# A change to a kernel

A Trainium2 kernel in Tile. Each change is traced through the code before it is run; then its result is given, and at the end why.

## The inputs

From the reference program:

~~~python
D_MODEL = 1024
BATCH = 1
SEQ = 1024
DEPTH = 1
HEAD_DIM = D_MODEL // 16
CONV_HEADS = 6
POOL_GROUPS = 4
SGU_HEADS = 6
CONV_W = CONV_HEADS * HEAD_DIM
POOL_W = POOL_GROUPS * HEAD_DIM
SGU_W = SGU_HEADS * HEAD_DIM
D_MIX = CONV_W + POOL_W + SGU_W
D_IN = 3 * CONV_W + POOL_W + 2 * SGU_W
CONV_K = 3
POOL_WINDOWS = (2, 4, 8, 16)
CHUNK = 128
N_EXPERTS = 32
N_GROUPS = 4
EXPERTS_PER_GROUP = N_EXPERTS // N_GROUPS
TOP_K = 2
D_FF = D_MODEL // 2
ROW_BLOCK = 128
ADA_CHUNKS = 6
DEEPNORM_ALPHA = (2 * DEPTH) ** 0.25
DEEPNORM_BETA = (8 * DEPTH) ** -0.25
LN_EPS = 1e-5
kernel_name = "hybrid_conv_pool_sgu_grouped_moe_deepnorm"
_drawn_inputs = setup_inputs
def setup_inputs(seed: int = 0) -> dict:
    key = jax.random.key(seed)
    ks = jax.random.split(key, 24)
    f32 = jnp.float32
    nrm = lambda k, shape, sc: jax.random.normal(k, shape, f32) * sc
    L, D = DEPTH, D_MODEL
    return {
        "x": nrm(ks[0], (BATCH, SEQ, D), 1.0),
        "c": nrm(ks[1], (BATCH, D), 1.0),
        "w_ada": nrm(ks[2], (L, D, ADA_CHUNKS * D), 0.5 * D ** -0.5),
        "b_ada": nrm(ks[3], (L, ADA_CHUNKS * D), 0.01),
        "w_in": nrm(ks[4], (L, D, D_IN), D ** -0.5),
        "conv_w": nrm(ks[5], (L, CONV_K, CONV_W), CONV_K ** -0.5),
        "conv_b": nrm(ks[6], (L, CONV_W), 0.01),
        "pool_w": nrm(ks[7], (L, POOL_GROUPS, HEAD_DIM, HEAD_DIM), HEAD_DIM ** -0.5),
        "pool_scale": 1.0 + nrm(ks[8], (L, POOL_W), 0.1),
        "sgu_ln_g": 1.0 + nrm(ks[9], (L, SGU_W), 0.01),
        "sgu_ln_b": nrm(ks[10], (L, SGU_W), 0.01),
        "sgu_w": nrm(ks[11], (L, SGU_HEADS, CHUNK, CHUNK), CHUNK ** -0.5),
        "sgu_b": 1.0 + nrm(ks[12], (L, SGU_HEADS, CHUNK), 0.01),
        "w_out": nrm(ks[13], (L, D_MIX, D), DEEPNORM_BETA * D_MIX ** -0.5),
        "ln1_g": 1.0 + nrm(ks[14], (L, D), 0.01),
        "ln1_b": nrm(ks[15], (L, D), 0.01),
        "w_router": nrm(ks[16], (D, N_EXPERTS), D ** -0.5),
        "b_router": nrm(ks[17], (N_EXPERTS,), 0.01),
        "w_gate": nrm(ks[18], (L, N_EXPERTS, D, D_FF), D ** -0.5),
        "w_up": nrm(ks[19], (L, N_EXPERTS, D, D_FF), D ** -0.5),
        "w_down": nrm(ks[20], (L, N_EXPERTS, D_FF, D), DEEPNORM_BETA * D_FF ** -0.5),
        "ln2_g": 1.0 + nrm(ks[21], (L, D), 0.01),
        "ln2_b": nrm(ks[22], (L, D), 0.01),
    }
def setup_inputs(seed=0):
    import zlib
    import numpy as np
    out = dict(_drawn_inputs(seed))
    spreads = {}
    factors = {'b_ada': 3.76,
     'conv_b': 23.793,
     'pool_scale': 6.601,
     'sgu_ln_g': 23.529,
     'sgu_ln_b': 37.513,
     'sgu_b': 25.058,
     'ln1_g': 4.267,
     'ln1_b': 4.443,
     'b_router': 5.821,
     'ln2_g': 170.983,
     'ln2_b': 172.814}
    for name, (base, spread) in spreads.items():
        noise = np.random.default_rng([zlib.crc32(name.encode()), seed]).standard_normal(out[name].shape)
        drawn = base * np.exp(spread * noise) if base else spread * noise
        out[name] = __import__('jax').numpy.asarray(drawn.astype(out[name].dtype))
    for name, factor in factors.items():
        out[name] = (out[name] * factor).astype(out[name].dtype)
    return out
~~~

## The kernel

This version passes the check below. Parts that the changes do not touch are left out, as marked.

~~~python
from contextlib import ExitStack
import concourse.bass as bass
import concourse.tile as tile
from concourse import mybir
from concourse._compat import with_exitstack
F32 = mybir.dt.float32
F32R = mybir.dt.float32r
BF = mybir.dt.bfloat16
I32 = mybir.dt.int32
U32 = mybir.dt.uint32
AF = mybir.ActivationFunctionType
OP = mybir.AluOpType
AX = mybir.AxisListType
PSUM = bass.MemoryType.PSUM
DRAM = bass.MemoryType.DRAM
P = 128
D = 1024
S = 1024
NT = S // P
KD = D // P
HD = 64
CW = 6 * HD
PW = 4 * HD
SW = 6 * HD
WINS = (2, 4, 8, 16)
NE = 32
NG = 4
EPG = NE // NG
FF = 512
KF = FF // P
ALPHA = 2.0 ** 0.25
EPS = 1e-5
NOTOK = 1 << 16
@with_exitstack
def hybrid_trunk(ctx: ExitStack, tc: tile.TileContext, x, c, w_ada, b_ada, w_in, conv_w, conv_b,
                 pool_w, pool_scale, sgu_ln_g, sgu_ln_b, sgu_w, sgu_b, w_out, ln1_g, ln1_b,
                 w_router, b_router, w_gate, w_up, w_down, ln2_g, ln2_b, out, dbg=None):
# ... lines 38 to 40 left out
    w_ada, b_ada, w_in, conv_w, conv_b = w_ada[0], b_ada[0], w_in[0], conv_w[0], conv_b[0]
    pool_w, pool_scale, sgu_w, sgu_b = pool_w[0], pool_scale[0], sgu_w[0], sgu_b[0]
    w_out, w_gate, w_up, w_down = w_out[0], w_gate[0], w_up[0], w_down[0]
    const = ctx.enter_context(tc.tile_pool(name="const", bufs=1))
    s8 = ctx.enter_context(tc.tile_pool(name="s8", bufs=8))
    rp = ctx.enter_context(tc.tile_pool(name="rp", bufs=9))
    qp = ctx.enter_context(tc.tile_pool(name="qp", bufs=12))
    sm = ctx.enter_context(tc.tile_pool(name="sm", bufs=2))
    zps = ctx.enter_context(tc.tile_pool(name="zps", bufs=3, space=PSUM))
    tps = ctx.enter_context(tc.tile_pool(name="tps", bufs=2, space=PSUM))
    dram = ctx.enter_context(tc.tile_pool(name="dram", bufs=1, space=DRAM))
    ctx.enter_context(tc.manual_schedule())
    def s8t(shape, name):
        return s8.tile(shape, F32R, tag="s8", name=name)
    def rt(shape, name, dt=F32):
        return rp.tile(shape, dt, tag="r", name=name)
    def qt(shape, name, dt=F32):
        return qp.tile(shape, dt, tag="q", name=name)
    def small(shape, name, dt=F32, bufs=2):
        return sm.tile(shape, dt, name=name, tag=name, bufs=bufs)
    def zp(name):
        return zps.tile([P, 2, 512], F32, tag="z", name=name)
    def tp(name):
        return tps.tile([P, 512], F32, tag="t", name=name)
    def bcast(v, n, parts=P, off=0):
        return bass.AP(tensor=v.tensor, offset=v.offset + off, ap=[[0, parts], [1, n]])
    rows = qt([22, P], "rows")
    nc.scalar.dma_start(rows[0:8], c.rearrange("o (k p) -> (o k) p", p=P))
    nc.scalar.dma_start(rows[8:17], conv_w.rearrange("j (b p) -> (j b) p", p=P))
    nc.scalar.dma_start(rows[17:20], conv_b.rearrange("(b p) -> b p", p=P))
    nc.scalar.dma_start(rows[20:22], pool_scale.rearrange("(b p) -> b p", p=P))
    jp = qt([P, P], "jp", I32)
# ... lines 73 to 79 stand in the diff
    ones = const.tile([P, P], F32, name="ones")
    nc.vector.memset(ones, 1.0)
    ones_b = const.tile([P, P], BF, name="ones_b")
    nc.vector.memset(ones_b, 1.0)
    tid = const.tile([P, NT], I32, name="tid")
    nc.gpsimd.iota(tid, pattern=[[P, NT]], base=0, channel_multiplier=1)
    eid = const.tile([P, NE], F32, name="eid")
    nc.gpsimd.iota(eid, pattern=[[1, NE]], base=0, channel_multiplier=0,
                   allow_small_or_imprecise_dtypes=True)
    gkey = const.tile([P, NG], F32, name="gkey")
    nc.gpsimd.iota(gkey, pattern=[[-1, NG]], base=NG, channel_multiplier=0,
                   allow_small_or_imprecise_dtypes=True)
    rcnt = const.tile([P, 2, 16], F32, name="rcnt")
    cnt = qt([P, 16], "cnt")
    nc.gpsimd.iota(cnt, pattern=[[1, 16]], base=1, channel_multiplier=0,
                   allow_small_or_imprecise_dtypes=True)
    for g, win in enumerate(WINS):
# ... lines 97 to 128 stand in the diff
    nc.vector.tensor_copy(par, pt_ps[:, :22])
# ... lines 130 to 161 stand in the diff
        def row(self, i):
            ps = zp("ada_ps")
            for h in range(2):
                nc.tensor.matmul(ps[:, h], ones, self.acc[:, i * D + h * 512:i * D + (h + 1) * 512],
# ... lines 166 to 179 stand in the diff
        return w
    def split_in(w):
        wh = qt([P, KD, P], "w_hi", F32R)
        nc.scalar.activation(wh, w, AF.Copy)
        wl = qt([P, KD, P], "w_lo", F32R)
        nc.vector.tensor_sub(wl, w, wh.bitcast(F32))
        return wh, wl
    G0, C0, X0, P0, U0, V0 = 0, CW, 2 * CW, 3 * CW, 3 * CW + PW, 3 * CW + PW + SW
    order = [("gc", 0, C0), ("gc", 1, C0 + P), ("gc", 2, C0 + 2 * P),
             ("xc", 0, X0), ("xc", 1, X0 + P), ("xc", 2, X0 + 2 * P),
             ("p", 0, P0), ("p", 1, P0 + P),
# ... lines 191 to 241 stand in the diff
            nc.vector.scalar_tensor_tensor(acc[:, lag:], pr[:, :S - lag], par[:, q:q + 1], acc[:, lag:],
                                           op0=OP.mult, op1=OP.add)
    def pool(b, ps):
        p0 = qt([P, S], "pool0")
        nc.scalar.activation(p0, ps, AF.Copy)
        means = qt([P, S], "poolm")
        cur, width = p0, 1
        while width < WINS[2 * b + 1]:
            nxt = qt([P, S], "poolw")
            nc.vector.tensor_add(nxt[:, width:], cur[:, width:], cur[:, :S - width])
            nc.scalar.activation(nxt[:, :width], cur[:, :width], AF.Copy)
            cur, width = nxt, 2 * width
            for g in (2 * b, 2 * b + 1):
                if WINS[g] == width:
                    sl = slice(HD * (g % 2), HD * (g % 2) + HD)
                    nc.vector.scalar_tensor_tensor(means[sl], cur[sl], 1.0 / width, p0[sl],
                                                   op0=OP.mult, op1=OP.subtract)
                    nc.vector.tensor_mul(means[sl, :width], cur[sl, :width], rcnt[sl, b, :width])
                    nc.vector.tensor_sub(means[sl, :width], means[sl, :width], p0[sl, :width])
        pool_in[b] = means
    def pool_mix(b):
# ... lines 263 to 287 stand in the diff
            for h in range(2):
# ... lines 289 to 298 stand in the diff
        later["ln1"] = ln1 = rt([P, 2, D], "ln1")
        nc.gpsimd.dma_start(ln1[:, 0], bcast(ln1_g[0], D))
        nc.gpsimd.dma_start(ln1[:, 1], bcast(ln1_b[0], D))
        later["mod"] = rt([P, 2, D], "mod")
        for j in (1, 2):
            a = Ada(j)
            for k in range(KD):
                w = a.load(k)
                a.add(k, w)
                if k < KD - 1:
                    yield
            if j == 1:
                later["g1"] = qt([P, D], "g1row")
                nc.scalar.activation(later["g1"], a.row(0), AF.Copy)
                nc.scalar.activation(later["mod"][:, 1], a.row(1), AF.Copy)
            else:
                ps = a.row(0)
                mod = later["mod"]
                nc.vector.scalar_tensor_tensor(mod[:, 0], ps, 1.0, ln1[:, 0], op0=OP.add, op1=OP.mult)
                t = qt([P, D], "t_b2")
                nc.vector.scalar_tensor_tensor(t, ps, 1.0, ln1[:, 1], op0=OP.add, op1=OP.mult)
                nc.vector.tensor_add(mod[:, 1], mod[:, 1], t)
                nc.scalar.activation(g2row, a.row(1), AF.Copy)
                nc.scalar.activation(ln1, ln1, AF.Copy, scale=ALPHA)
# ... lines 323 to 338 stand in the diff
        elif kind == "xc":
            conv(b, flat(ps))
        elif kind == "p":
            pool(b, flat(ps))
        elif kind == "v":
# ... lines 344 to 376 stand in the diff
        nc.sync.dma_start(xres[i], x[2 * i * P:(2 * i + 2) * P].rearrange("(a p) d -> p a d", p=P))
    blocks = list(range(NE))
    blocks.insert(4, NE)
    NBK = len(blocks)
    chunks = []
    for n in range(NBK + 1):
        if n < NBK:
            chunks += [(w_gate, blocks[n], 0), (w_up, blocks[n], 0), (w_gate, blocks[n], 1), (w_up, blocks[n], 1)]
        if n:
            chunks += [(w_down, blocks[n - 1], 0), (w_down, blocks[n - 1], 1)]
    loaded = []
    over = {}
    def any_chunk(w, h):
        t = rt([P, 2048], "w_raw")
        a = w.shape[1] // P // 2
        nc.gpsimd.indirect_dma_start(
            out=t, out_offset=None, in_=w.rearrange("e (p h a) n -> (e p h) (a n)", p=P, h=2, a=a),
            in_offset=bass.IndirectOffsetOnAxis(ap=over["w"][:, h:h + 1], axis=0))
        return t
    def load_chunk():
# ... lines 397 to 400 left out
        if e == NE:
            loaded.append(any_chunk(w, h))
            return
        t = rt([P, 2048], "w_raw")
        nc.sync.dma_start(t, w[e].rearrange("(p a) n -> p (a n)", p=P)[:, h * 2048:(h + 1) * 2048])
        loaded.append(t)
    def split_tile(w):
        wh = s8t([P, 2048], "wh")
        nc.scalar.activation(wh, w, AF.Copy)
        wl = s8t([P, 2048], "wl")
        nc.vector.tensor_sub(wl, w, wh.bitcast(F32))
        return wh, wl
# ... lines 413 to 446 stand in the diff
        nc.scalar.activation(xn, z, AF.Identity, scale=rs, bias=nb_)
        mod, ln1 = later["mod"], later["ln1"]
        nc.vector.tensor_mul(z, xn, mod[:, 0])
        h = qt([P, KD, P], "h2")
        nc.vector.tensor_add(h.rearrange("q k p -> q p k"), z.rearrange("q (p k) -> q p k", k=KD),
                             mod[:, 1].rearrange("q (p k) -> q p k", k=KD))
        hrows[t] = h
        nc.gpsimd.dma_start(hrow[t * P:(t + 1) * P], h.rearrange("q k p -> q (k p)"))
        nc.gpsimd.tensor_tensor(xn, xn, ln1[:, 0], op=OP.mult)
        nc.gpsimd.tensor_tensor(xn, xn, ln1[:, 1], op=OP.add)
# ... lines 457 to 466 stand in the diff
            ps = tp("h2t_ps")
# ... lines 468 to 478 stand in the diff
        pr = small([P, NE], "r_p")
        nc.scalar.activation(pr, lg, AF.Exp, bias=m[:, 1:2], accum_out=m[:, 2:3])
        nc.vector.reciprocal(m[:, 3:4], m[:, 2:3])
        nc.vector.tensor_scalar(pr, pr, m[:, 3:4], None, op0=OP.mult)
        top = small([P, NG, 8], "r_top")
        for g in range(NG):
            nc.vector.max(top[:, g], pr[:, g * EPG:(g + 1) * EPG])
        gs = small([P, NG], "r_gs")
        nc.vector.tensor_add(gs, top[:, :, 0], top[:, :, 1])
        gm = small([P, 2], "r_gm")
        nc.vector.tensor_reduce(gm[:, 0:1], gs, axis=AX.X, op=OP.max)
        nc.vector.scalar_tensor_tensor(gs, gs, gm[:, 0:1], gkey, op0=OP.is_equal, op1=OP.mult)
        nc.vector.tensor_reduce(gm[:, 1:2], gs, axis=AX.X, op=OP.max)
        nc.vector.tensor_scalar(gs, gs, gm[:, 1:2], None, op0=OP.is_equal)
        nc.vector.tensor_scalar(gs, gs, 1.0, 2.0, op0=OP.subtract, op1=OP.mult)
        pv = pr.rearrange("p (g e) -> p g e", g=NG)
        nc.vector.tensor_add(pv, pv, gs[:, :, None].to_broadcast([P, NG, EPG]))
        v8 = small([P, 8], "r_v8")
        nc.vector.max(v8, pr)
        i8 = small([P, 8], "r_i8", U32)
        nc.vector.max_index(i8, v8, pr)
        ef = small([P, 2], "r_ef")
        nc.vector.tensor_copy(ef, i8[:, 0:2])
        oh = small([P, 2, NE], "r_oh")
        for j in range(2):
            nc.vector.tensor_scalar(oh[:, j], eid, ef[:, j:j + 1], None, op0=OP.is_equal)
        mask = small([P, NE], "r_mask", BF)
        nc.vector.tensor_add(mask, oh[:, 0], oh[:, 1])
        pay = small([P, 2, 2], "r_pay", I32, bufs=3)
        nc.vector.tensor_copy(pay[:, :, 0], tid[:, t:t + 1].to_broadcast([P, 2]))
        sw = small([P, 2], "r_sw")
        nc.vector.tensor_add(sw[:, 0:1], v8[:, 0:1], v8[:, 1:2])
        nc.vector.reciprocal(sw[:, 1:2], sw[:, 0:1])
        nc.vector.tensor_scalar(pay.bitcast(F32)[:, :, 1], v8[:, 0:2], sw[:, 1:2], None, op0=OP.mult)
        picks[t] = oh, mask, pay
    def route_b(t):
        oh, mask, pay = picks.pop(t)
        ps = tp("pos_ps")[:, :NE]
        nc.tensor.matmul(ps, before, mask, start=True, stop=t == 0)
        if t:
            nc.tensor.matmul(ps, ones_b, seen, start=False, stop=True)
        nc.vector.tensor_add(seen, seen, mask)
        dst = small([P, NE], "r_dst", bufs=1)
        nc.vector.scalar_tensor_tensor(dst, ps, float(NE), eid, op0=OP.mult, op1=OP.add)
        scr = small([P, NE], "r_scr", bufs=1)
        df = small([P, 2], "r_df")
        for j in range(2):
            nc.vector.scalar_tensor_tensor(scr, dst, 1.0, oh[:, j], op0=OP.mult, op1=OP.mult,
                                           accum_out=df[:, j:j + 1])
        di = small([P, 2], "r_di", I32)
        nc.vector.tensor_copy(di, df)
        for j in range(2):
            nc.gpsimd.memset(spacer, 0.0)
            st = nc.gpsimd.indirect_dma_start(
                out=table, out_offset=bass.IndirectOffsetOnAxis(ap=di[:, j:j + 1], axis=0),
                in_=pay[:, j], in_offset=None)
# ... lines 535 to 559 stand in the diff
    trips = const.tile([P, NE], F32, name="trips")
    trip_i = const.tile([P, 2], I32, name="trip_i")
    rowbase = const.tile([P, 3], F32, name="rowbase")
    nc.gpsimd.iota(rowbase[:, 0:2], pattern=[[1, 2]], base=0, channel_multiplier=2,
                   allow_small_or_imprecise_dtypes=True)
    nc.gpsimd.iota(rowbase[:, 2:3], pattern=[[0, 1]], base=0, channel_multiplier=NE,
                   allow_small_or_imprecise_dtypes=True)
    def count_over():
        ps = tp("cnt_ps")[:, :NE]
        nc.tensor.matmul(ps, ones_b, seen, start=True, stop=True)
        nc.vector.tensor_scalar(left[:, 0], ps, float(-P), None, op0=OP.add)
        nc.vector.memset(left[:, 1], 1.0)
        nc.vector.tensor_scalar(trips, left[:, 0], 0.0, None, op0=OP.is_gt)
        for m in range(1, S // P - 1):
            nc.vector.scalar_tensor_tensor(trips, left[:, 0], float(m * P), trips, op0=OP.is_gt, op1=OP.add)
        tot = small([P, 1], "o_tot")
        nc.vector.tensor_reduce(tot, trips, axis=AX.X, op=OP.add)
        nc.vector.tensor_scalar(trip_i[:, 0:1], tot, -1.0, 0.0, op0=OP.add, op1=OP.max)
    def next_over():
        v8 = small([P, 8], "o_v8")
        nc.vector.max(v8, left[:, 0])
        i8 = small([P, 8], "o_i8", U32)
        nc.vector.max_index(i8, v8, left[:, 0])
        ef = small([P, 2], "o_ef")
        nc.vector.tensor_copy(ef[:, 0:1], i8[:, 0:1])
        oh = small([P, NE], "o_oh")
        nc.vector.tensor_scalar(oh, eid, ef[:, 0:1], None, op0=OP.is_equal)
        scr = small([P, NE], "o_scr")
        nc.vector.scalar_tensor_tensor(scr, left[:, 1], 1.0, oh, op0=OP.mult, op1=OP.mult, accum_out=ef[:, 1:2])
        nc.vector.scalar_tensor_tensor(left[:, 0], oh, float(-P), left[:, 0], op0=OP.mult, op1=OP.add)
        nc.vector.tensor_add(left[:, 1], left[:, 1], oh)
        at = small([P, 3], "o_at")
        nc.vector.tensor_scalar(at[:, 0:1], ef[:, 0:1], float(2 * P), None, op0=OP.mult)
        wi = small([P, 2], "o_wi", I32)
        nc.vector.tensor_scalar(wi, rowbase[:, 0:2], at[:, 0:1], None, op0=OP.add)
        nc.vector.scalar_tensor_tensor(at[:, 1:2], ef[:, 1:2], float(P * NE), ef[:, 0:1], op0=OP.mult, op1=OP.add)
        ti = small([P, 1], "o_ti", I32)
        nc.vector.tensor_add(ti, at[:, 1:2], rowbase[:, 2:3])
        tb = small([P, 2], "o_tb", I32)
        nc.gpsimd.indirect_dma_start(out=tb, out_offset=None, in_=table,
                                     in_offset=bass.IndirectOffsetOnAxis(ap=ti, axis=0))
        over["w"], over["t"] = wi, tb
    count_over()
    next_over()
    xg = [qt([P, D], f"xg{i}") for i in range(3)]
    for g in xg:
        nc.gpsimd.memset(g, 0.0)
    bound = S - 1
    def slots(n):
        e = blocks[n]
        return over["t"] if e == NE else tab[:, e]
    def gather(idx, dst):
        nc.gpsimd.indirect_dma_start(
            out=dst, out_offset=None, in_=hrow, in_offset=bass.IndirectOffsetOnAxis(ap=idx, axis=0),
            bounds_check=bound, oob_is_err=False)
    xs, hs, wsp = {}, {}, {}
    def turn_part(e, src, g):
        if g == 0:
            xs[e] = qt([P, KD, P], "x_hi", F32R), qt([P, KD, P], "x_lo", F32R)
        hi, lo = xs[e]
        ps = tp("xg_ps")
        for j in range(4):
            nc.tensor.transpose(ps[:, j * P:(j + 1) * P], src[:, (4 * g + j) * P:(4 * g + j + 1) * P], ident)
        o = hi[:, 4 * g:4 * g + 4].rearrange("p a b -> p (a b)")
        nc.scalar.activation(o, ps, AF.Copy)
        nc.vector.tensor_sub(lo[:, 4 * g:4 * g + 4].rearrange("p a b -> p (a b)"), ps, o.bitcast(F32))
    def gate_up_part(e, ps, k, m, part):
        hi, lo = xs[e]
        wh, wl = part
        for k in range(k, k + 4):
            o = slice((k % 4) * 512, (k % 4 + 1) * 512)
            nc.tensor.matmul(ps[:, m], hi[:, k], wh[:, o], start=k == 0, stop=False)
            nc.tensor.matmul(ps[:, m], hi[:, k], wl[:, o], start=False, stop=False)
            nc.tensor.matmul(ps[:, m], lo[:, k], wh[:, o], start=False, stop=k == KD - 1)
    GU_ORDER = ((0, 0), (0, 1), (4, 0), (4, 1))
    def swiglu(e, ps):
        gh = qt([P, 2, FF], "m_gh")
# ... lines 637 to 641 left out
    def turn_h(e):
        h = hs.pop(e)
        ps = tp("mh_ps")
        for j in range(KF):
            nc.tensor.transpose(ps[:, j * P:(j + 1) * P], h[:, j], ident)
        hl_ = qt([P, 2, KF, P], "m_hl", F32R)
        hi, lo = hl_[:, 0], hl_[:, 1]
        nc.scalar.activation(hi.rearrange("p a b -> p (a b)"), ps, AF.Copy)
        nc.vector.tensor_sub(lo.rearrange("p a b -> p (a b)"), ps, hi.rearrange("p a b -> p (a b)").bitcast(F32))
        return hi, lo
    def down_part(hl_, ps, i, part):
        hi, lo = hl_
        wh, wl = part
        for k in (2 * i, 2 * i + 1):
            for h in range(2):
                o = slice((k % 2) * D + h * 512, (k % 2) * D + h * 512 + 512)
                nc.tensor.matmul(ps[:, h], hi[:, k], wh[:, o], start=k == 0, stop=False)
                nc.tensor.matmul(ps[:, h], hi[:, k], wl[:, o], start=False, stop=False)
                nc.tensor.matmul(ps[:, h], lo[:, k], wh[:, o], start=False, stop=k == KF - 1)
    def give(ps, wgt, idx):
        o = qt([P, D], "m_o")
        nc.vector.scalar_tensor_tensor(o, flat(ps), wgt, g2row, op0=OP.mult, op1=OP.mult)
        nc.gpsimd.indirect_dma_start(
            out=acc_d, out_offset=bass.IndirectOffsetOnAxis(ap=idx, axis=0), in_=o, in_offset=None,
            bounds_check=bound, oob_is_err=False, compute_op=OP.add)
# ... lines 667 to 679 left out
    gu = [take() for _ in range(4)]
    for n in range(NBK + 1):
        here, nxt = n < NBK, n + 1 < NBK
        if n + 2 < NBK:
            gather(slots(n + 2)[:, 0:1], xg[(n + 2) % 3])
        if here:
            ps = zp("gu_ps")
# ... lines 687 to 690 left out
        if here:
# ... lines 692 to 694 left out
        if n:
            dn.append(take())
        if here:
# ... lines 698 to 701 left out
        if here:
            gate_up_part(n, ps, *GU_ORDER[3], gu[3])
        if nxt:
            gu2.append(take())
        if here:
            swiglu(n, ps)
        if n:
            po = zp("d_ps")
            for i in range(2):
                down_part(hl_, po, i, dn[i])
                if nxt:
                    gu2.append(take())
# ... lines 714 to 718 left out
    trip = nc.values_load(trip_i[0:1, 0:1], min_val=0, max_val=S * 2 // P - 1)
    with tc.For_i(0, trip, 1):
# ... lines 721 to 725 left out
        ps = zp("gu_ps")
        for k, m in GU_ORDER:
            gate_up_part("x", ps, k, m, split_tile(any_chunk((w_gate, w_up)[m], k // 4)))
        swiglu("x", ps)
        hl_ = turn_h("x")
        po = zp("d_ps")
        for i in range(2):
            down_part(hl_, po, i, split_tile(any_chunk(w_down, i)))
        give(po, t.bitcast(F32)[:, 1:2], t[:, 0:1])
# ... lines 735 to 747 stand in the diff
def kernel(**inputs):
    import numpy as _np
    import concourse.bacc as _bacc
    from concourse.bass_utils import run_bass_kernel_spmd as _run
    nc = _bacc.Bacc("TRN2", target_bir_lowering=False, num_devices=1)
    arrays, args = {}, {}
    for name in _INS:
        a = _np.ascontiguousarray(inputs[name])
        arrays[f"in_{name}_dram"] = a
        args[name] = nc.dram_tensor(f"in_{name}_dram", a.shape, mybir.dt.from_np(a.dtype), kind="ExternalInput").ap()
    out = nc.dram_tensor("out_0_dram", (1, S, D), F32, kind="ExternalOutput").ap()
# ... lines 759 to 762 left out
~~~

## The check

Each version is built for the chip and then run in the instruction-level simulator with its race detector on. The run must end, and the outputs must be finite and agree with the reference within bounds. A version can fail by a data race, a semaphore race, a deadlock, NaN or inf, wrong values, a read of memory that it has not written, or a refusal by the build. The simulator fills memory that was never written with NaN and refuses most reads of bytes that still belong to an earlier tile. Tile gives a tile its slot at its first write; tiles of one tag take their slots in the order in which the code first writes them, while other ready work may be reordered; a deadlock over slots is found when the kernel is built.

## Change 1, to the kernel above

~~~diff
--- before.py
+++ after.py
@@ -73,7 +73,7 @@
     nc.gpsimd.iota(jp, pattern=[[1, P]], base=0, channel_multiplier=-1)
     ident = const.tile([P, P], F32, name="ident")
     nc.vector.tensor_scalar(ident, jp, 0.0, None, op0=OP.is_equal)
-    upper = qt([P, P], "upper")
+    upper = const.tile([P, P], F32, name="upper")
     nc.vector.tensor_scalar(upper, jp, 0.0, None, op0=OP.is_ge)
     before = const.tile([P, P], BF, name="before")
     nc.vector.tensor_scalar(before, jp, 0.0, None, op0=OP.is_gt)
@@ -97,32 +97,35 @@
         h0 = HD * (g % 2)
         nc.vector.tensor_scalar(rcnt[h0:h0 + HD, g // 2], cnt[h0:h0 + HD], float(win), None, op0=OP.min)
     nc.vector.reciprocal(rcnt, rcnt)
-    sw_raw = rt([P, 6, P], "sw_raw")
-    nc.gpsimd.dma_start(sw_raw, sgu_w.rearrange("h t s -> t h s"))
+    eps = const.tile([P, 1], F32, name="eps")
+    nc.vector.memset(eps, EPS)
     pw = const.tile([P, 2, P], F32, name="pw")
     nc.gpsimd.memset(pw, 0.0)
-    for g in range(4):
-        h0 = HD * (g % 2)
-        nc.gpsimd.dma_start(pw[h0:h0 + HD, g // 2, h0:h0 + HD], pool_w[g])
     bs = const.tile([P, 3, P], F32, name="bs")
-    for h in range(2):
-        nc.gpsimd.dma_start(bs[h * HD:(h + 1) * HD],
-                            bass.AP(tensor=sgu_b.tensor, offset=sgu_b.offset + h * P,
-                                    ap=[[0, HD], [2 * P, 3], [1, P]]))
     lnv = const.tile([P, 2, SW], F32, name="lnv")
-    nc.gpsimd.dma_start(lnv[:, 0], bcast(sgu_ln_g[0], SW))
-    nc.gpsimd.dma_start(lnv[:, 1], bcast(sgu_ln_b[0], SW))
     wr = const.tile([P, KD, NE], F32, name="wr")
-    nc.gpsimd.dma_start(wr, w_router.rearrange("(p k) e -> p k e", k=KD))
-    br = const.tile([P, NE], F32, name="br")
-    nc.gpsimd.dma_start(br, bcast(b_router, NE))
+    br = const.tile([NE, 1], F32, name="br")
+    def load_params():
+        sw_raw = rt([P, 6, P], "sw_raw")
+        nc.sync.dma_start(sw_raw, sgu_w.rearrange("h t s -> t h s"))
+        for g in range(4):
+            h0 = HD * (g % 2)
+            nc.sync.dma_start(pw[h0:h0 + HD, g // 2, h0:h0 + HD], pool_w[g])
+        for h in range(2):
+            nc.sync.dma_start(bs[h * HD:(h + 1) * HD],
+                              bass.AP(tensor=sgu_b.tensor, offset=sgu_b.offset + h * P,
+                                      ap=[[0, HD], [2 * P, 3], [1, P]]))
+        nc.sync.dma_start(lnv[:, 0], bcast(sgu_ln_g[0], SW))
+        nc.sync.dma_start(lnv[:, 1], bcast(sgu_ln_b[0], SW))
+        nc.sync.dma_start(wr, w_router.rearrange("(p k) e -> p k e", k=KD))
+        nc.sync.dma_start(br, b_router.rearrange("(e o) -> e o", o=1))
+        return sw_raw
     table = dram.tile([S * NE, 2], I32, name="table")
     hrow = dram.tile([S, D], F32, name="hrow")
     acc_d = dram.tile([S, D], F32, name="acc_d")
     fill = qt([P, S * NE // P, 2], "fill", I32)
     nc.gpsimd.memset(fill[:, :, 0], NOTOK)
     nc.gpsimd.memset(fill[:, :, 1], 0)
-    nc.gpsimd.dma_start(table.rearrange("(p j) w -> p (j w)", p=P), fill.rearrange("p j w -> p (j w)"))
     pt_ps = tp("pt_ps")
     nc.tensor.transpose(pt_ps[:, :22], rows, ident[:22, :22])
     par = const.tile([P, 22], F32, name="par")
@@ -130,32 +133,25 @@
     cact = const.tile([P, KD], F32, name="cact")
     nc.scalar.activation(cact, par[:, 0:8], AF.Silu)
     wst = const.tile([P, 6, P], F32, name="wst")
-    for g in range(2):
-        ps = tp("ws_ps")
-        for j in range(3):
-            nc.tensor.transpose(ps[:, j * P:(j + 1) * P], sw_raw[:, 3 * g + j], ident)
-        nc.vector.tensor_mul(wst[:, 3 * g:3 * g + 3], ps[:, :3 * P].rearrange("p (h t) -> p h t", t=P),
-                             upper[:, None, :].to_broadcast([P, 3, P]))
-    def rsqrt(v, n, name):
-        w = small([P, 4, n], "rs" + name)
-        nc.vector.tensor_scalar(w[:, 0], v, EPS, None, op0=OP.add)
-        wi = w.bitcast(I32)
-        nc.vector.tensor_scalar(wi[:, 1], wi[:, 0], 1, None, op0=OP.logical_shift_right)
-        nc.vector.tensor_scalar(wi[:, 2], wi[:, 1], -1.0, float(0x5f3759df), op0=OP.mult, op1=OP.add)
-        for _ in range(4):
-            nc.vector.tensor_mul(w[:, 3], w[:, 2], w[:, 2])
-            nc.vector.scalar_tensor_tensor(w[:, 3], w[:, 3], -0.5, w[:, 0], op0=OP.mult, op1=OP.mult)
-            nc.vector.scalar_tensor_tensor(w[:, 2], w[:, 3], 1.5, w[:, 2], op0=OP.add, op1=OP.mult)
-        return w[:, 2]
+    def turn_ws(sw_raw):
+        for g in range(2):
+            ps = tp("ws_ps")
+            for j in range(3):
+                nc.tensor.transpose(ps[:, j * P:(j + 1) * P], sw_raw[:, 3 * g + j], ident)
+            nc.vector.tensor_mul(wst[:, 3 * g:3 * g + 3], ps[:, :3 * P].rearrange("p (h t) -> p h t", t=P),
+                                 upper[:, None, :].to_broadcast([P, 3, P]))
+    def rstd(o, v):
+        nc.scalar.activation(o, v, AF.Sqrt, bias=eps)
+        nc.vector.reciprocal(o, o)
     class Ada:
         def __init__(self, j):
             self.j = j
             self.acc = rt([P, 2 * D], f"ada_acc{j}")
             nc.gpsimd.memset(self.acc, 0.0)
-            nc.gpsimd.dma_start(self.acc[0:1], b_ada[None, j * 2 * D:(j + 1) * 2 * D])
+            (nc.gpsimd if j else nc.scalar).dma_start(self.acc[0:1], b_ada[None, j * 2 * D:(j + 1) * 2 * D])
         def load(self, k):
             w = rt([P, 2 * D], "ada_w")
-            nc.sync.dma_start(w, w_ada[k * P:(k + 1) * P, self.j * 2 * D:(self.j + 1) * 2 * D])
+            (nc.gpsimd if self.j else nc.sync).dma_start(w, w_ada[k * P:(k + 1) * P, self.j * 2 * D:(self.j + 1) * 2 * D])
             return w
         def add(self, k, w):
             nc.vector.scalar_tensor_tensor(self.acc, w, cact[:, k:k + 1], self.acc, op0=OP.mult, op1=OP.add)
@@ -166,14 +162,16 @@
                                  start=True, stop=True)
             return ps.rearrange("p a b -> p (a b)")
     ada0 = Ada(0)
-    for k in range(KD):
-        w = ada0.load(k)
-        ada0.add(k, w)
+    nc.gpsimd.dma_start(table.rearrange("(p j) w -> p (j w)", p=P), fill.rearrange("p j w -> p (j w)"))
     xt = []
-    for i in range(4):
+    def load_xt(i):
         t = rt([P, 2, D], "x_in")
         nc.sync.dma_start(t, x[2 * i * P:(2 * i + 2) * P].rearrange("(a p) d -> p a d", p=P))
         xt.append(t)
+    load_xt(0)
+    load_xt(1)
+    for k in range(KD):
+        ada0.add(k, ada0.load(k))
     def load_in(c0):
         w = qt([P, KD, P], "w_in")
         nc.sync.dma_start(w, w_in[:, c0:c0 + P].rearrange("(k p) n -> p k n", p=P))
@@ -191,51 +189,53 @@
              ("v", 0, V0), ("v", 1, V0 + P), ("v", 2, V0 + 2 * P),
              ("gb", 0, G0), ("gb", 1, G0 + P), ("gb", 2, G0 + 2 * P),
              ("u", 0, U0), ("u", 1, U0 + P), ("u", 2, U0 + 2 * P)]
-    raw = {i: load_in(order[i][2]) for i in range(2)}
-    cs_ps = tp("cs_ps")
-    for j in range(16):
-        nc.tensor.matmul(cs_ps[:, j:j + 1], ada0.acc[:, j * P:(j + 1) * P], ones[:, 0:1], start=True, stop=True)
-    sh1 = const.tile([P, KD], F32, name="sh1")
-    nc.vector.tensor_copy(sh1, cs_ps[:, 0:8])
-    sc1 = const.tile([P, KD], F32, name="sc1")
-    nc.vector.tensor_scalar(sc1, cs_ps[:, 8:16], 1.0, None, op0=OP.add)
+    raw = {i: load_in(order[i][2]) for i in range(3)}
+    load_xt(2)
+    load_xt(3)
+    sw_raw = load_params()
+    raw[3] = load_in(order[3][2])
+    split = {i: split_in(raw.pop(i)) for i in range(3)}
+    cond = const.tile([P, 2, KD], F32, name="cond")
+    for g in range(2):
+        for h in range(2):
+            ps = tp("cs_ps")
+            for j in range(4):
+                c0 = h * D + (4 * g + j) * P
+                nc.tensor.transpose(ps[:, j * P:(j + 1) * P], ada0.acc[:, c0:c0 + P], ident)
+            nc.vector.tensor_reduce(cond[:, h, 4 * g:4 * g + 4], ps.rearrange("p (j q) -> p j q", q=P),
+                                    axis=AX.X, op=OP.add)
+        nc.vector.tensor_scalar(cond[:, 1, 4 * g:4 * g + 4], cond[:, 1, 4 * g:4 * g + 4], 1.0, None, op0=OP.add)
     hh = [s8t([P, 2, S], f"hh{i}") for i in range(4)]
     hl = [s8t([P, 2, S], f"hl{i}") for i in range(4)]
-    split = {0: split_in(raw[0])}
-    for half in range(2):
-        for k in range(KD):
-            ps = tp("xt_ps")
-            for j in range(4):
-                t = half * 4 + j
-                nc.tensor.transpose(ps[:, j * P:(j + 1) * P], xt[t // 2][:, t % 2, k * P:(k + 1) * P], ident)
-            hf = qt([P, 512], "hf")
-            nc.scalar.activation(hf, ps, AF.Identity, scale=sc1[:, k:k + 1], bias=sh1[:, k:k + 1])
-            o = (slice(None), k % 2, slice(half * 512, half * 512 + 512))
-            nc.vector.tensor_copy(hh[k // 2][o], hf)
-            nc.vector.tensor_sub(hl[k // 2][o], hf, hh[k // 2][o].bitcast(F32))
-    split[1] = split_in(raw[1])
-    y = {}
-    def yb(b):
-        if b // 2 not in y:
-            y[b // 2] = rt([P, 2, S], f"y{b // 2}")
-        return y[b // 2][:, b % 2]
-    def z_block(i):
+    def make_h(half, k):
+        ps = tp("xt_ps")
+        for j in range(4):
+            t = half * 4 + j
+            nc.tensor.transpose(ps[:, j * P:(j + 1) * P], xt[t // 2][:, t % 2, k * P:(k + 1) * P], ident)
+        hf = qt([P, 512], "hf")
+        nc.scalar.activation(hf, ps, AF.Identity, scale=cond[:, 1, k:k + 1], bias=cond[:, 0, k:k + 1])
+        o = (slice(None), k % 2, slice(half * 512, half * 512 + 512))
+        nc.vector.tensor_copy(hh[k // 2][o], hf)
+        nc.vector.tensor_sub(hl[k // 2][o], hf, hh[k // 2][o].bitcast(F32))
+    def z_part(i, ps, k, h):
         wh, wl = split[i]
-        ps = zp("z_ps")
-        for k in range(KD):
-            st, en = k == 0, k == KD - 1
-            for h in range(2):
-                rhh = hh[k // 2][:, k % 2, h * 512:(h + 1) * 512]
-                rhl = hl[k // 2][:, k % 2, h * 512:(h + 1) * 512]
-                nc.tensor.matmul(ps[:, h], wh[:, k], rhh, start=st, stop=False)
-                nc.tensor.matmul(ps[:, h], wh[:, k], rhl, start=False, stop=False)
-                nc.tensor.matmul(ps[:, h], wl[:, k], rhh, start=False, stop=en)
-        return ps
-    gc_sb, pool_in = {}, {}
+        st, en = k == 0, k == KD - 1
+        rhh = hh[k // 2][:, k % 2, h * 512:(h + 1) * 512]
+        rhl = hl[k // 2][:, k % 2, h * 512:(h + 1) * 512]
+        nc.tensor.matmul(ps[:, h], wh[:, k], rhh, start=st, stop=False)
+        nc.tensor.matmul(ps[:, h], wh[:, k], rhl, start=False, stop=False)
+        nc.tensor.matmul(ps[:, h], wl[:, k], rhh, start=False, stop=en)
+    y = []
+    def put_y(b, write):
+        if not y:
+            y.extend(rt([P, KD, 2 * P], f"y{i}") for i in range(4))
+        for i in range(4):
+            write(y[i][:, b], slice(2 * i * P, (2 * i + 2) * P))
+    gc_sb, pool_in, conv_acc, mixed = {}, {}, {}, {}
     def conv(b, ps):
         pr = qt([P, S], "prod")
         nc.vector.tensor_mul(pr, ps, gc_sb[b])
-        acc = yb(b)
+        acc = conv_acc[b] = qt([P, S], "conv")
         nc.scalar.activation(acc, pr, AF.Identity, scale=par[:, 14 + b:15 + b], bias=par[:, 17 + b:18 + b])
         for lag in (1, 2):
             q = 14 + b - 3 * lag
@@ -263,25 +263,28 @@
         ps = zp("pm_ps")
         for h in range(2):
             nc.tensor.matmul(ps[:, h], pw[:, b], pool_in[b][:, h * 512:(h + 1) * 512], start=True, stop=True)
-        nc.scalar.activation(yb(3 + b), ps.rearrange("p a b -> p (a b)"), AF.Copy, scale=par[:, 20 + b:21 + b])
+        put_y(3 + b, lambda o, sl: nc.scalar.activation(o, flat(ps)[:, sl], AF.Copy, scale=par[:, 20 + b:21 + b]))
     def flat(ps):
         return ps.rearrange("p a b -> p (a b)")
     vt, vn = {}, []
-    def v_norm(t):
+    v_mv = const.tile([P, NT, 2], F32, name="v_mv")
+    def v_turn(t):
         ps = tp("v_ps")[:, :SW]
         for b in range(3):
             nc.tensor.transpose(ps[:, b * P:(b + 1) * P], vt[b][:, t * P:(t + 1) * P], ident)
+        if t % 4 == 0:
+            vn.append(rt([P, 4, SW], f"vn{t // 4}"))
         st = small([P, 6], "v_st")
         nc.vector.bn_stats(st, ps)
-        mv = small([P, 2], "v_mv")
-        nc.vector.bn_aggr(mv, st)
-        rs = rsqrt(mv[:, 1:2], 1, "v")
-        if t % 4 == 0:
-            vn.append(rt([P, 4, SW], f"vn{t // 4}"))
-        o = vn[t // 4][:, t % 4]
-        nc.vector.tensor_scalar(o, ps, mv[:, 0:1], rs, op0=OP.subtract, op1=OP.mult)
-        nc.gpsimd.tensor_tensor(o, o, lnv[:, 0], op=OP.mult)
-        nc.gpsimd.tensor_tensor(o, o, lnv[:, 1], op=OP.add)
+        nc.vector.bn_aggr(v_mv[:, t], st)
+        nc.scalar.activation(vn[t // 4][:, t % 4], ps, AF.Copy)
+    def v_norm(g):
+        rstd(v_mv[:, 4 * g:4 * g + 4, 1], v_mv[:, 4 * g:4 * g + 4, 1])
+        for j in range(4):
+            o, mv = vn[g][:, j], v_mv[:, 4 * g + j]
+            nc.vector.tensor_scalar(o, o, mv[:, 0:1], mv[:, 1:2], op0=OP.subtract, op1=OP.mult)
+        for i, op in enumerate((OP.mult, OP.add)):
+            nc.gpsimd.tensor_tensor(vn[g], vn[g], lnv[:, i:i + 1].to_broadcast([P, 4, SW]), op=op)
     def sgu_mix(j):
         ps = zp("mix_ps")
         for n in range(NT):
@@ -289,10 +292,9 @@
                 hd = 2 * j + h
                 nc.tensor.matmul(ps[h * HD:(h + 1) * HD, n // 4, (n % 4) * P:(n % 4 + 1) * P],
                                  vn[n // 4][:, n % 4, hd * HD:(hd + 1) * HD], wst[:, hd], start=True, stop=True)
-        m = qt([P, NT, P], "mix")
-        nc.vector.tensor_add(m, flat(ps).rearrange("p (n t) -> p n t", t=P),
+        mixed[j] = qt([P, S], "mix")
+        nc.vector.tensor_add(mixed[j].rearrange("p (n t) -> p n t", t=P), flat(ps).rearrange("p (n t) -> p n t", t=P),
                              bs[:, j:j + 1, :].to_broadcast([P, NT, P]))
-        nc.vector.tensor_mul(yb(5 + j), yb(5 + j), m.rearrange("p n t -> p (n t)"))
     g2row = const.tile([P, D], F32, name="g2row")
     later = {}
     def rest_of_ada():
@@ -323,16 +325,8 @@
             yield
     ada_steps = rest_of_ada()
     nb = len(order)
-    for i, (kind, b, _) in enumerate(order):
-        if i + 2 < nb:
-            raw[i + 2] = load_in(order[i + 2][2])
-        if kind not in ("gc", "u"):
-            next(ada_steps, None)
-            next(ada_steps, None)
-        ps = z_block(i)
-        if kind == "gb" and b == 0:
-            for t in range(NT):
-                v_norm(t)
+    def finish(i, ps):
+        kind, b, _ = order[i]
         if kind == "gc":
             gc_sb[b] = qt([P, S], "gc")
             nc.scalar.activation(gc_sb[b], flat(ps), AF.Copy)
@@ -344,33 +338,59 @@
             vt[b] = qt([P, S], "vt")
             nc.scalar.activation(vt[b], flat(ps), AF.Copy)
         elif kind == "gb":
-            nc.vector.tensor_mul(yb(b), flat(ps), yb(b))
+            put_y(b, lambda o, sl: nc.vector.tensor_mul(o, flat(ps)[:, sl], conv_acc[b][:, sl]))
         else:
-            nc.scalar.activation(yb(5 + b), flat(ps), AF.Copy)
+            put_y(5 + b, lambda o, sl: nc.vector.tensor_mul(o, flat(ps)[:, sl], mixed[b][:, sl]))
+    zs3 = [zp("z_ps") for _ in range(3)]
+    for h in range(2):
+        for k in range(KD):
+            make_h(h, k)
+            for i in range(3):
+                z_part(i, zs3[i], k, h)
+    turn_ws(sw_raw)
+    for i in range(3):
+        finish(i, zs3[i])
+        for _ in range(2):
+            next(ada_steps, None)
+    split[3] = split_in(raw.pop(3))
+    raw[4] = load_in(order[4][2])
+    split[4] = split_in(raw.pop(4))
+    for i in range(5, 7):
+        raw[i] = load_in(order[i][2])
+    for i in range(3, nb):
+        kind, b, _ = order[i]
+        if i + 4 < nb:
+            raw[i + 4] = load_in(order[i + 4][2])
+        if kind == "u":
+            sgu_mix(b)
+        ps = zp("z_ps")
+        for k in range(KD):
+            for h in range(2):
+                z_part(i, ps, k, h)
+        del split[i]
+        for _ in range(2):
+            next(ada_steps, None)
+        finish(i, ps)
         if i + 2 < nb:
             split[i + 2] = split_in(raw.pop(i + 2))
-    for _ in ada_steps:
-        pass
-    wo_raw = []
-    for i in range(4):
-        w = rt([P, 2, D], "wo_raw")
-        nc.sync.dma_start(w, w_out[2 * i * P:(2 * i + 2) * P].rearrange("(a p) n -> p a n", p=P))
-        wo_raw.append(w)
+        if kind == "v" and b == 0:
+            for p in range(2):
+                pool_mix(p)
+        if kind == "gb" and b < 2:
+            for t in range(4 * b, 4 * b + 4):
+                v_turn(t)
+            v_norm(b)
     woh, wol = [], []
-    for b in range(2):
-        pool_mix(b)
-    for i in range(4):
-        if i:
-            sgu_mix(i - 1)
-        w = wo_raw[i]
-        nc.vector.tensor_mul(w, w, later["g1"][:, None, :].to_broadcast([P, 2, D]))
-        woh.append(s8t([P, 2, D], f"woh{i}"))
-        wol.append(s8t([P, 2, D], f"wol{i}"))
-        nc.scalar.activation(woh[i], w, AF.Copy)
-        nc.vector.tensor_sub(wol[i], w, woh[i].bitcast(F32))
-    if dbg is not None and "y" in dbg:
-        for i in range(4):
-            nc.sync.dma_start(dbg["y"][2 * i * P:(2 * i + 2) * P].rearrange("(a p) n -> p a n", p=P), y[i])
+    def load_wo(k):
+        w = qt([P, D], "wo_raw")
+        nc.sync.dma_start(w, w_out[k * P:(k + 1) * P])
+        return w
+    def split_wo(k, w):
+        if k % 2 == 0:
+            woh.append(s8t([P, 2, D], "woh"))
+            wol.append(s8t([P, 2, D], "wol"))
+        nc.scalar.activation(woh[-1][:, k % 2], w, AF.Copy)
+        nc.vector.tensor_sub(wol[-1][:, k % 2], w, woh[-1][:, k % 2].bitcast(F32))
     xres = {}
     def load_x(i):
         xres[i] = rt([P, 2, D], "x_res")
@@ -413,34 +433,33 @@
     ysp, hrows, zs, hts = {}, {}, {}, {}
     def split_y(t):
         hi, lo = qt([P, KD, P], "y_hi", F32R), qt([P, KD, P], "y_lo", F32R)
-        for i in range(4):
-            nc.scalar.activation(hi[:, 2 * i:2 * i + 2], y[i][:, :, t * P:(t + 1) * P], AF.Copy)
-        for i in range(4):
-            nc.vector.tensor_sub(lo[:, 2 * i:2 * i + 2], y[i][:, :, t * P:(t + 1) * P],
-                                 hi[:, 2 * i:2 * i + 2].bitcast(F32))
+        v = y[t // 2][:, :, t % 2 * P:(t % 2 + 1) * P]
+        nc.scalar.activation(hi, v, AF.Copy)
+        nc.vector.tensor_sub(lo, v, hi.bitcast(F32))
         ysp[t] = hi, lo
-    def project(t):
-        hi, lo = ysp.pop(t)
-        ps = zp("o_ps")
-        for k in range(KD):
+    def project(t, ps, ks):
+        hi, lo = ysp[t]
+        for k in ks:
             for h in range(2):
                 wh = woh[k // 2][:, k % 2, h * 512:(h + 1) * 512]
                 wl = wol[k // 2][:, k % 2, h * 512:(h + 1) * 512]
                 nc.tensor.matmul(ps[:, h], hi[:, k], wh, start=k == 0, stop=False)
                 nc.tensor.matmul(ps[:, h], hi[:, k], wl, start=False, stop=False)
                 nc.tensor.matmul(ps[:, h], lo[:, k], wh, start=False, stop=k == KD - 1)
-        zs[t] = flat(ps)
     def norm_stats(z, name):
         st = small([P, 2, 6], name + "_st")
         for h in range(2):
             nc.vector.bn_stats(st[:, h], z[:, h * 512:(h + 1) * 512])
         mv = small([P, 2], name + "_mv")
         nc.vector.bn_aggr(mv, st)
-        return mv, rsqrt(mv[:, 1:2], 1, name)
-    def residual(t):
+        rstd(mv[:, 1:2], mv[:, 1:2])
+        return mv
+    def residual(t, ps):
         z = qt([P, D], "z1")
-        nc.vector.scalar_tensor_tensor(z, xres[t // 2][:, t % 2], ALPHA, zs.pop(t), op0=OP.mult, op1=OP.add)
-        mv, rs = norm_stats(z, "n1")
+        nc.vector.tensor_mul(z, flat(ps), later["g1"])
+        nc.vector.scalar_tensor_tensor(z, xres[t // 2][:, t % 2], ALPHA, z, op0=OP.mult, op1=OP.add)
+        mv = norm_stats(z, "n1")
+        rs = mv[:, 1:2]
         nb_ = small([P, 1], "n1_nb")
         nc.vector.scalar_tensor_tensor(nb_, mv[:, 0:1], -1.0, rs, op0=OP.mult, op1=OP.mult)
         xn = qt([P, D], "xn")
@@ -457,10 +476,10 @@
         nc.gpsimd.dma_start(acc_d[t * P:(t + 1) * P], xn)
     seen = const.tile([P, NE], BF, name="seen")
     nc.gpsimd.memset(seen, 0.0)
-    picks = {}
+    picks, logits = {}, {}
     scatters = []
     spacer = const.tile([1, 1], F32, name="spacer")
-    def route_a(t):
+    def route_turn(t):
         h = hrows.pop(t)
         ht = qt([P, KD, P], "h2t")
         for g in range(2):
@@ -468,11 +487,19 @@
             for j in range(4):
                 nc.tensor.transpose(ps[:, j * P:(j + 1) * P], h[:, 4 * g + j], ident)
             nc.scalar.activation(ht[:, 4 * g:4 * g + 4], ps.rearrange("p (a b) -> p a b", b=P), AF.Copy)
-        ps = tp("lg_ps")[:, :NE]
+        hts[t] = ht
+    def route_logits(t):
+        ht = hts.pop(t)
+        ps = tp("lt_ps")
         for k in range(KD):
-            nc.tensor.matmul(ps, ht[:, k], wr[:, k], start=k == 0, stop=k == KD - 1)
-        lg = small([P, NE], "lg", bufs=1)
-        nc.vector.tensor_add(lg, ps, br)
+            nc.tensor.matmul(ps[:NE, :P], wr[:, k], ht[:, k], start=k == 0, stop=k == KD - 1)
+        lt = small([NE, P], "lt")
+        nc.scalar.activation(lt, ps[:NE, :P], AF.Identity, bias=br)
+        lg = tp("lg_ps")[:, :NE]
+        nc.tensor.transpose(lg, lt, ident[:NE, :NE])
+        logits[t] = lg
+    def route_pick(t):
+        lg = logits.pop(t)
         m = small([P, 4], "r_m")
         nc.vector.tensor_reduce(m[:, 0:1], lg, axis=AX.X, op=OP.max)
         nc.vector.tensor_scalar(m[:, 1:2], m[:, 0:1], -1.0, None, op0=OP.mult)
@@ -535,25 +562,36 @@
             for o in scatters:
                 tc.declare_no_dep(st.ins, o.ins, reason="slots of other assignments")
             scatters.append(st)
-    split_y(0)
+    w = [load_wo(k) for k in range(KD)]
     load_x(0)
     load_x(1)
+    for k in range(KD):
+        split_wo(k, w[k])
+        if k == 1:
+            split_y(0)
     for t in range(NT + 2):
-        if t < NT:
-            project(t)
-            if t + 1 < NT:
-                split_y(t + 1)
+        here, before_ = t < NT, 1 <= t <= NT
+        if here:
+            ps = zp("o_ps")
+            project(t, ps, range(0, 6))
+        if t + 1 < NT:
+            split_y(t + 1)
+        if before_:
+            route_turn(t - 1)
+        if t >= 2:
+            route_b(t - 2)
+        if here:
+            project(t, ps, range(6, 8))
+        if before_:
+            route_logits(t - 1)
+        if here:
             if t % 2 == 1 and t // 2 + 2 < 4:
                 load_x(t // 2 + 2)
-            residual(t)
-        if t >= 2:
-            route_b(t - 2)
-        if 1 <= t <= NT:
-            route_a(t - 1)
+            residual(t, ps)
+        if before_:
+            route_pick(t - 1)
         if t >= 3:
             load_chunk()
-    if dbg is not None and "h2" in dbg:
-        hh_ = const.tile([P, NT, D], F32, name="dbgh")
     tab = const.tile([P, NE, 2], I32, name="tab")
     nc.sync.dma_start(tab, table[0:P * NE].rearrange("(p e) w -> p e w", p=P))
     left = const.tile([P, 2, NE], F32, name="left")
@@ -735,13 +773,17 @@
     ln2 = rt([P, 2, D], "ln2")
     nc.sync.dma_start(ln2[:, 0], bcast(ln2_g[0], D))
     nc.sync.dma_start(ln2[:, 1], bcast(ln2_b[0], D))
+    zt = []
     for t in range(NT):
-        z = qt([P, D], "z2")
-        nc.sync.dma_start(z, acc_d[t * P:(t + 1) * P])
-        mv, rs = norm_stats(z, "n2")
+        if t % 2 == 0:
+            zt.append(rt([P, 2, D], "z2"))
+        nc.sync.dma_start(zt[-1][:, t % 2], acc_d[t * P:(t + 1) * P])
+    for t in range(NT):
+        z = zt[t // 2][:, t % 2]
+        mv = norm_stats(z, "n2")
         nc.vector.scalar_tensor_tensor(z, z, mv[:, 0:1], ln2[:, 0], op0=OP.subtract, op1=OP.mult)
-        nc.vector.scalar_tensor_tensor(z, z, rs, ln2[:, 1], op0=OP.mult, op1=OP.add)
-        nc.sync.dma_start(out[t * P:(t + 1) * P], z)
+        nc.vector.scalar_tensor_tensor(z, z, mv[:, 1:2], ln2[:, 1], op0=OP.mult, op1=OP.add)
+        nc.scalar.dma_start(out[t * P:(t + 1) * P], z)
 _INS = ["x", "c", "w_ada", "b_ada", "w_in", "conv_w", "conv_b", "pool_w", "pool_scale", "sgu_ln_g", "sgu_ln_b",
         "sgu_w", "sgu_b", "w_out", "ln1_g", "ln1_b", "w_router", "b_router", "w_gate", "w_up", "w_down",
         "ln2_g", "ln2_b"]
~~~

### Trace

1. Hunks in order.
 - `upper` moves from tag q to const. `eps` is new. The parameter loads go to the sync queue inside `load_params`, and `br` becomes [32, 1].
 - `turn_ws` wraps the `ws_ps` transposes. `rstd` replaces `rsqrt`. `Ada` loads change queue.
 - The first two `x_in` tiles are loaded earlier. Three `w_in` blocks are loaded at once, then a fourth. `cond` replaces `sh1`/`sc1`.
 - `make_h` and `z_part` are new. `y` becomes four [P, 8, 256] tiles of tag r. `conv_acc` moves from tag r to tag q.
 - `v_turn`/`v_norm` are split, with `v_mv` new. `mixed` is held in tag q.
 - Three open z tiles now come before the main loop, and its weight prefetch grows from i+2 to i+4.
 - `wo_raw` goes to tag q. `g1` is applied in `residual`. Routing is split into turn, logits and pick. The final z2 tiles go to tag r.

2. Space. Tag r is 9*8192 = 73728 bytes, s8 is 8*8192 = 65536 and q is 12*4096 = 49152, together 188416. The printed const tiles come to about 17312 (with `upper`, `wst`, `lnv`, `g2row`). The small tiles, with `lt` at 2*512, come to about 4640. The sum is 210368 against 212992, the roughly 208 KiB usable per partition that the Trainium skill's SBUF page gives. It fits on the printed lines. PSUM is 3*2 + 2 = 8 banks.

3. `cond`: does a transpose plus a free-axis sum equal the old matmul with ones? `ada0.acc[:, c0:c0+P]` turned puts column c on partition c, and `tensor_reduce` over q sums the 128 partial rows. h=0 is the shift; h=1 is the scale, and 1.0 is added to it. Same values.

4. Three open groups: `zs3` takes all three z slots and no other z tile is written until `finish(0)`. Each `ps[:, h]` is one bank with one group, started at k=0 and ended at k=7. No start flag clears another group's bits.

5. `y` layout: `put_y` writes block b of all four tiles. conv gives 0..2, pool 3 and 4, sgu 5..7, so all eight are written. `split_y(t)` reads tile t//2, columns (t%2)*128. `load_wo(k)` takes rows k*128, and split pair k//2 is what `project` reads.

6. `g1` moved: (y·w)·g1 equals y·(w·g1) to rounding. `later["g1"]` is written at the 8th `next`, before use.

7. Logits: `wr[:, k]` [128, 32] stationary gives ps[:32, :128]. Bias `br` is per expert, then the transpose gives [128, 32]. `lg` stays in one t slot while `residual` writes no t tile, and `route_b` precedes it. Closed by `logits.pop(t)` in the same trip.

8. `rstd`: Sqrt with bias `eps`, memset beforehand, then reciprocal in place. `v_mv[:, 4*g:4*g+4, 1]` is written by four `bn_aggr` first. Legal.

9. Tag r while y and vn are live: ln1, mod, y0..y3 and two vn make 8. `x_res` 0 and 1 follow after vn is read by `sgu_mix(2)`, and x_res2 makes 9. At t=4, ln1, mod, y2, y3, three `x_res` and two chunks make 9. It never needs a later release that stands behind it.

10. Tag q, 12 slots. Is there still room with conv sums, `g1row` and three raw blocks alive? `ada_steps` takes 2 trips per block, so `g1row` appears at i=3. The order is gc 0-2, xc 3-5, p 6-7, v 8-10, gb 11-13, u 14-16.

11. i=6. Live after `z_part(6)`: g1, conv 0..2, raw 8, 9, 10, split 7 (two) = 9. `pool(0)` writes p0 (10), poolw (11), poolm (12), then a second poolw (13) while the first three are all still needed. The release must come from split 7, whose last reader is `z_part(7)`. Those matmuls stand next on TensorE, need nothing from `pool(0)`, and a z slot is free. Two slots come back, so engines running side by side get past this. A builder that placed tiles strictly by text order would already stop here.

12. i=7: g1, conv 3, means0, raw 9..11 = 8 once `z_part(8)` frees split 8; plus p0, two poolw and poolm = 12. Just enough. At i=8, `split[10]` needs means0 and means1 freed by the two `pm_ps` matmul pairs, which need only free z slots. That passes. i=9 and i=10 are relieved by z10 and z11 in the same way.

13. i=11 (gb0). raw 15 is loaded. `put_y(0, ...)` frees conv 0. Live: g1 (1), conv 1 and 2 (2), raw 13, 14, 15 (3), vt 0..2 (3), split 12 (2) = 11. `split_in(raw.pop(13))` writes `w_hi` on ScalarE, slot 12. `w_lo` on VectorE is the thirteenth.

14. Who can release? raw 13 is read by that same `tensor_sub`. raw 14 and 15 are split later. conv 1 and 2 wait for gb1 and gb2. `g1` waits for `residual`. The vt tiles wait for all eight `v_turn`. Split 12 waits for `z_part(12)`.

15. Can `z_part(12)` run first, as z7 did? On TensorE the transposes of `for t in range(4 * b, 4 * b + 4): v_turn(t)` stand before it. They use tag t with two slots. `v_turn(2)` needs `v_turn(0)`'s bank, which is read by `nc.vector.bn_stats(st, ps)`. On VectorE that instruction stands behind the blocked `tensor_sub` for `w_lo`. The ring is: w_lo → split 12 → z_part(12) → v_turn(2) → bn_stats(0) → w_lo.

16. What could open it? Moving `bn_stats` before `tensor_sub` on VectorE, or `z_part(12)` before the transposes on TensorE. The whole kernel stands under `tc.manual_schedule()`, whose name suggests that written order is kept on each engine. If ready work is still reordered, `bn_stats(0)` is ready and the ring opens.

17. i=12: g1, conv 2, raw 14..16, vt 3, split 13 (two) = 10, plus two = 12. It fits, so i=11 is the one closed ring. In the tail, g1 and eight `wo_raw` make 9; two are released before `y_hi`/`y_lo`.

18. Weighing: values, shapes, PSUM groups and first writes all close. The fault left is slot demand on tag q: 13 tiles against 12 at block 11, with the release behind the request in each engine's written order. With written order kept, the build finds a cycle. With free reordering, the version would pass. The forecast is a deadlock over slots, with real doubt about the scheduler's freedom.

Verdict before the run: it deadlocks (chance of passing: 42 in 100).

### Result

The version deadlocked.

~~~text
DeadlockException: Deadlock detected!
Tile v_ps_1231 (needed by I-1232, InstMatmult from kernel.py::274) is waiting for a slot of tag 't' of pool 'tps' (bufs=2); all of that tag's slots are held by v_ps_1214, v_ps_1223.
Tile w_lo_1212 (needed by I-1213, InstTensorTensor from kernel.py::183) is waiting for a slot of tag 'q' of pool 'qp' (bufs=12); all of that tag's slots are held by conv_721, conv_788, g1row_640, vt_1017, vt_1092, vt_1149, w_hi_1151, w_hi_1210, w_in_1041, w_in_1098, w_in_1155, w_lo_1153.
If the tiles on a line above must be live at the same time, raise bufs= for their tag or give some of them another tag.
  line 801, in kernel: with tile.TileContext(nc) as tc:
~~~

## Trying a fix

Steps 13 to 15 found this ring: `w_lo_1212` is the thirteenth q tile at block 11, and `v_ps_1231` is `v_turn(2)`. The twelve holders match that count. The added `v_turn` loop must precede `split_in`, so that `z_part(12)` can release `w_hi_1151` and `w_lo_1153`.

~~~diff
--- before.py
+++ after.py
@@ -372,4 +372,8 @@
             next(ada_steps, None)
         finish(i, ps)
+        if kind == "gb" and b < 2:
+            for t in range(4 * b, 4 * b + 4):
+                v_turn(t)
+            v_norm(b)
         if i + 2 < nb:
             split[i + 2] = split_in(raw.pop(i + 2))
@@ -377,8 +381,4 @@
             for p in range(2):
                 pool_mix(p)
-        if kind == "gb" and b < 2:
-            for t in range(4 * b, 4 * b + 4):
-                v_turn(t)
-            v_norm(b)
     woh, wol = [], []
     def load_wo(k):
~~~

`bn_stats` now precedes the blocked `tensor_sub`, so the transposes drain, `z_part(12)` runs and two q slots return. At block 12 the `vt` tiles end before split 14, leaving at most 9 q tiles after it. No tile or byte is added, and tag r keeps its first-write order. What remains is a second fault in the tail, routing or numerics that the build has not yet reached; the counts there close. Chance of passing: 77 in 100.

The patched version passed the check.

The run confirms that moving the `v_turn` and `v_norm` calls opens the ring and that no second build fault stood behind it; values and races pass too. The patched version was not run on a chip. The patch cures the fault. It gives up starting `split_in` for blocks 13 and 14 ahead of the `v` work on ScalarE and VectorE. Block 11 still asks for a thirteenth q tile, now granted after `z_part(12)`.

## Why change 1 failed

By the build's slot rule a tile waits, when all slots of its tag are held, until a holder is released, so under `tc.manual_schedule()` the releasing instruction must not stand, through any engine's queue, behind the waiting one. The earlier kernel kept conv sums in tag r and prefetched `i + 2`. By count, block 11 there needed 11 of 12: g1, three `vt`, two pool means, one raw and four split tiles.

On a chip. The build stops while the instructions are being ordered, so no program exists and nothing reaches a chip.

The trace in hindsight. The forecast was right. Steps 13 to 15 decided it, and they hold.

Step 9 is false twice. "x_res2 makes 9": `split_y(1)` has already read `y0`, so ln1, mod, y1 to y3 and three `x_res` make 8. "three `x_res` and two chunks make 9": at t=4 `residual(3)` has read x_res1, so two `x_res` stand, and `split_y(5)` has read `y2` before `load_chunk()`, so ln1, mod, y3, two `x_res` and two chunks make 7.

Step 16 rested on a guess about `manual_schedule`. The result settles that doubt: ready work was not moved past the blocked instruction. The patched version passed by the first opening that step 16 names, `bn_stats` before `tensor_sub`. The result also bears out step 11, whose thirteenth tile at i=6 did not stop the build.

To carry over. When a change deepens prefetch or moves long-lived tiles into a shared tag, or moves the instructions that read them last, count that tag's live tiles at each block. Where the count exceeds `bufs`, check whether the releasing instruction stands, on any engine, behind one that waits, directly or through other waits, for the new tile.
